# A change to a kernel

A Trainium2 kernel in raw Bass. Each change is traced through the code before it is run; then its result is given, and at the end why.

## The inputs

From the reference program:

~~~python
D_MODEL = 2048
BATCH = 1
SEQ = 256
DEPTH = 2
N_MIXERS = 4
HEAD_DIM = 128
GROUP_WIDTH = D_MODEL // N_MIXERS
MIX_WIDTH = N_MIXERS * GROUP_WIDTH
N_HEADS = GROUP_WIDTH // HEAD_DIM
Q_BLOCK = 128
ROPE_THETA = 10000.0
RMS_EPS = 1e-6
NEG_INF = -1e30
CMP_LEN = 32
CMP_STRIDE = 16
CMP_HIDDEN = HEAD_DIM
SEL_LEN = 64
SEL_TOPN = 16
WINDOW = 512
FORCED_BONUS = 1e6
MLA_Q_RANK = 384
MLA_KV_RANK = 128
MLA_NOPE = 128
MLA_ROPE = 64
MLA_V = 128
IN_WIDTH = sum(width for _, width in IN_SPLITS)
DEPTH_2 = 1
HEAD_DIM_2 = 64
A_HEADS = 8
A_WIDTH = A_HEADS * HEAD_DIM_2
DILATED_PAIRS = ((128, 1), (512, 4), (2048, 16))
B_WIDTH = 512
CONV_WIDTH = 31
C_Q_HEADS = 16
C_KV_HEADS = 2
C_WIDTH = C_Q_HEADS * HEAD_DIM_2
C_WINDOW = 128
MIX_WIDTH_2 = A_WIDTH + B_WIDTH + C_WIDTH
IN_WIDTHS = (A_WIDTH, A_WIDTH, A_WIDTH,
             B_WIDTH, B_WIDTH,
             C_WIDTH, C_KV_HEADS * HEAD_DIM_2, C_KV_HEADS * HEAD_DIM_2)
IN_WIDTH_2 = sum(IN_WIDTHS)
BLOCK = 128
EPS = 1e-6
def setup_inputs(seed=0):
    out = dict(first_inputs(seed))
    for name, value in second_inputs(seed + 1).items():
        if name != "x":
            out[name + "_2"] = value
    return out
def setup_inputs(seed=0):
    import zlib
    import numpy as np
    out = dict(_drawn_inputs(seed))
    spreads = {}
    factors = {'nsa_cmp_pos_k': 22.356,
     'nsa_cmp_pos_v': 6.719,
     'mla_q_norm_g': 8.0,
     'mla_kv_norm_g': 7.518,
     'norm1_g_2': 8.0,
     'a_q_g_2': 8.0,
     'a_k_g_2': 8.0,
     'conv_b_2': 25.149,
     'conv_ln_g_2': 45.393,
     'conv_ln_b_2': 43.131,
     'c_q_g_2': 8.0,
     'c_k_g_2': 8.0,
     'c_sinks_2': 149.316,
     'norm2_g_2': 6.082}
    for name, (base, spread) in spreads.items():
        noise = np.random.default_rng([zlib.crc32(name.encode()), seed]).standard_normal(out[name].shape)
        drawn = base * np.exp(spread * noise) if base else spread * noise
        out[name] = jnp.asarray(drawn.astype(out[name].dtype))
    for name, factor in factors.items():
        out[name] = (out[name] * factor).astype(out[name].dtype)
    return out
~~~

## The kernel

This version passes the check below. Parts that the changes do not touch are left out, as marked.

~~~python
from contextlib import ExitStack
import numpy as np
import concourse.bass as bass
from concourse import mybir
P = 128
F32 = mybir.dt.float32
F32R = mybir.dt.float32r
BF16 = mybir.dt.bfloat16
ALU = mybir.AluOpType
ACT = mybir.ActivationFunctionType
AX = mybir.AxisListType.X
LAYERS = 2
DM = 2048
T = 256
TB = T // P
KT = DM // P
EPS = 1e-6
NEG = -1e30
H = 4
HD = 128
SCALE = HD ** -0.5
MLA_SCALE = (128 + 64) ** -0.5
CMP_LEN, CMP_STRIDE = 32, 16
# ... lines 24 to 27 left out
DFF = 5632
GN = 512
# ... lines 30 to 35 stand in the diff
    ("nsa_q", ((2048, 512),), "t"),
    ("nsa_win_small", ((3072, 268), (5388, 4), (6416, 64)), "t"),
# ... lines 38 to 63 left out
        self.pair, self.operand, self.ktiles, self.first, self.last = pair, operand, ktiles, first, last
# ... lines 65 to 78 left out
def output_slots_2():
    def both(pairs):
        return [output_unit("w_out_2", g, pair, 1, 4) for g in (0, 1) for pair in pairs]
    slots = [both((4, 5)), both((6, 7)), [], [], both((2, 3)), [], [], both((0, 1))]
    slots[0][2].after_mid = 15
    slots[1][0].after_mid = 16
    slots[7][0].after_mid = 22
# ... lines 86 to 94 left out
NSLOT_2 = len(SLOTS_2)
# ... lines 96 to 194 left out
def build(nc, d, out):
    with ExitStack() as ctx:
# ... lines 197 to 200 left out
        def sem(name):
            return ctx.enter_context(nc.semaphore(name))
# ... lines 203 to 206 left out
        xh = sb("xh", [P, KT, T], F32R)
        xl = sb("xl", [P, KT, T], F32R)
        small = sb("small", [P, 256])
        ident = sb("ident", [P, P])
        ident_b = sb("ident_b", [P, P], BF16)
        tri_up = sb("tri_up", [P, P])
# ... lines 213 to 216 left out
        cursor = [0]
        def cols(n):
# ... lines 219 to 225 stand in the diff
        cursor[0] = 64
        neg_max, den, factor = cols(8), cols(8), cols(8)
        branch = cols(24)
        row_ok = cols(2)
        fox_u, fox_sp = cols(8), cols(8)
        forget_b = cols(4)
        q_norm, kv_norm = cols(3), cols(1)
        col_bias = cols(16)
        hidT, hid_e = cols(2 * NCMP), cols(2 * NCMP)
        cmp_max, cmp_den, gate_0 = cols(8), cols(8), cols(8)
        block2_cursor = cursor[0]
        cursor[0] = 88
        gq_c, gk_c, gq_a, gk_a = cols(1), cols(1), cols(1), cols(1)
        conv_b, ln_g, ln_b = cols(4), cols(4), cols(4)
        sinks, neg_sinks, sink_e = cols(16), cols(16), cols(8)
        cursor[0] = max(cursor[0], block2_cursor)
        mh, ml = sb("mh", [P, KT, T], F32R), sb("ml", [P, KT, T], F32R)
        w1 = [sb("w1k", [P, CMP_LEN, HD]), sb("w1v", [P, CMP_LEN, HD])]
        xn, y = sb("xn", [P, TB, DM]), sb("y", [P, TB, DM])
# ... lines 245 to 263 left out
        bias = sb("bias", [P, 512])
# ... lines 265 to 272 left out
        pos_in = nc.alloc_sbuf_tensor_at("pos_in", [P, 2, HD], F32, offset=at["y"] + 14 * 1024 + 512)
        posT = nc.alloc_sbuf_tensor_at("posT", [P, 2, CMP_LEN], F32, offset=at["y"] + 15 * 1024 + 512)
        mh2, ml2 = sb("mh2", [P, KT, T], F32R), sb("ml2", [P, KT, T], F32R)
        xn2 = sb("xn2", [P, TB, DM])
        prob2, probT2 = sb("prob2", [P, 1536]), sb("probT2", [P, 1536])
# ... lines 278 to 288 left out
        conv_sq, conv_stat = sb("conv_sq", [P, 4, T]), sb("conv_stat", [P, 3, T])
        conv_raw = sb("conv_raw", [P, 512])
        ah, al = sb("ah", [P, FFN_KT, T], F32R), sb("al", [P, FFN_KT, T], F32R)
        xn3 = sb("xn3", [P, TB, DM])
        silu, act_a = sb("silu", [P, TB, 512]), sb("act", [P, TB, 512])
        psum = ctx.enter_context(nc.psum_tensor("psum", [P, 8, 512], F32))
        acc = [psum[:, 0:2, :], psum[:, 2:4, :]]
        accf = [a.rearrange("p b c -> p (b c)") for a in acc]
        st = psum[:, 4:8, :].rearrange("p b c -> p (b c)")
        all_banks = psum[:, :, :].rearrange("p b c -> p (b c)")
        raw_loaded = [sem(f"raw_loaded{i}") for i in range(RAW_SLOTS)]
        hi_done = sem("hi_done")
        lo_done = sem("lo_done")
        unit_used = sem("unit_used")
        stage_done = sem("stage_done")
        act_mid_done = sem("act_mid_done")
        dve_mid_done = sem("dve_mid_done")
        named = {}
        def s(name):
            if name not in named:
                named[name] = sem(name)
# ... lines 310 to 315 stand in the diff
        post_g_loaded = sem("post_g_loaded")
        block2_loads = sem("block2_loads")
        out_stored = sem("out_stored")
# ... lines 319 to 325 stand in the diff
        BIAS_DMAS = [len(GROUPS[g][1]) for g in BIAS_GROUPS]
# ... lines 327 to 353 left out
        def after(units, slots):
            return Place(LAYERS * LAYER_UNITS + units, LAYERS * NSLOT + slots,
                         [LAYERS * q + units // RAW_SLOTS for q in LAYER_PIECES], 1, True)
# ... lines 357 to 359 left out
        wait_passed = {name: sem(f"{name}_wait_passed") for name in ("sp", "pe", "act", "dve")}
        def stand_alone(eng, name):
            eng.sem_inc(wait_passed[name], 1)
        def load_unit(sp, place, n, unit, src):
            sp.wait_ge(lo_done, place.units + n + 1)
# ... lines 365 to 370 left out
        def split_high(place, n, unit):
# ... lines 372 to 375 left out
            act.activation(wh[:, n % SPLIT_SLOTS, 0:k, 0:unit.n], raw[:, n % RAW_SLOTS, 0:k, 0:unit.n],
                           ACT.Copy).then_inc(hi_done, 1)
        def split_low(place, n, unit):
# ... lines 379 to 381 left out
            dve.tensor_tensor(out=wl[:, n % SPLIT_SLOTS, 0:k, 0:unit.n], in0=raw[:, n % RAW_SLOTS, 0:k, 0:unit.n],
                              in1=wh[:, n % SPLIT_SLOTS, 0:k, 0:unit.n].bitcast(F32),
                              op=ALU.subtract).then_inc(lo_done, 1)
        def multiply(place, n, unit, operand=None):
            pe = nc.tensor
            if unit.after_mid is not None:
                pe.wait_ge(act_mid_done, place.slots + unit.after_mid + 2)
                pe.wait_ge(dve_mid_done, place.slots + unit.after_mid + 2)
            pe.wait_ge(lo_done, RAW_SLOTS + place.units + n + 1)
            ah_, al_ = operands[operand or unit.operand]
            slot, out_ = n % SPLIT_SLOTS, acc[unit.pair]
            for kk, kt in enumerate(unit.kts):
                first = unit.first and kk == 0
                last = unit.last and kk == len(unit.kts) - 1
                hi_w, lo_w = wh[:, slot, kk, 0:unit.n], wl[:, slot, kk, 0:unit.n]
                if unit.layout == "t":
                    for tb in range(TB):
# ... lines 399 to 402 left out
                        ins = pe.matmul(o, al_[:, kt, tok], hi_w, start=False, stop=last)
                else:
                    for j in range(H):
# ... lines 406 to 410 left out
                        ins = pe.matmul(o, hi_w[:, f], al_[:, kt, :], start=False, stop=last,
                                        skip_group_check=True)
            ins.then_inc(unit_used, 1)
        def pe_stage(place, h, stage):
            pe = nc.tensor
            pe.wait_ge(act_mid_done, place.slots + h + 1)
            pe.wait_ge(dve_mid_done, place.slots + h + 1)
# ... lines 418 to 420 left out
        def act_mid(place, h, mid):
            act = nc.scalar
            act.wait_ge(stage_done, place.slots + h + 2)
# ... lines 424 to 426 left out
        def dve_mid(place, h, mid):
            dve = nc.vector
            dve.wait_ge(stage_done, place.slots + h + 2)
            stand_alone(dve, "dve")
            mid()
            dve.drain().then_inc(dve_mid_done, 1)
# ... lines 433 to 449 left out
        def pe_values(terms, o, width=HD):
# ... lines 451 to 462 left out
        def act_softmax(place, name, p):
            act = nc.scalar
            act.wait_ge(s(name + "_max"), place.once)
            for blk, base, n in ((0, 1024, P), (1, 0, 256)):
                for h in range(4):
                    ins = act.activation(p[:, base + h * n:base + (h + 1) * n], st[:, base + h * n:base + (h + 1) * n],
                                         ACT.Exp, bias=neg_max[:, blk * 4 + h:blk * 4 + h + 1],
                                         accum_out=den[:, blk * 4 + h:blk * 4 + h + 1])
            act.drain().then_inc(s(name + "_exp"), 1)
        def dve_softmax(place, name):
# ... lines 473 to 476 left out
            dve.wait_ge(s(name + "_exp"), place.once)
            dve.reciprocal(factor, den)
            dve.drain()
        def act_copy_half(dst):
            nc.scalar.activation(dst[:, 0:1024], st[:, 0:1024], ACT.Copy)
# ... lines 482 to 496 left out
        def dve_rope(src, dst, tmp, cos, sin, m, half, parts=P):
# ... lines 498 to 502 left out
            dve.tensor_tensor(out=t4[:, :, 0, :], in0=s4[:, :, 1, :], in1=over(sin[:, 0, :], m), op=ALU.mult)
            dve.tensor_tensor(out=t4[:, :, 1, :], in0=s4[:, :, 0, :], in1=over(sin[:, 1, :], m), op=ALU.mult)
# ... lines 505 to 560 stand in the diff
                for tb in range(TB):
                    pe.transpose(st[:, bank * 512 + j * T + tb * P:bank * 512 + j * T + (tb + 1) * P],
                                 o[:, tb, j * P:(j + 1) * P], ident[:, :])
        def act_mix_high(place, name, hi, kt0, bank):
            nc.scalar.activation(hi[:, kt0:kt0 + 4, :].rearrange("p k t -> p (k t)"),
                                 st[:, bank * 512:bank * 512 + 1024], ACT.Copy).then_inc(s(name + "_mix_high"), 1)
        def dve_mix_low(place, name, hi, lo, kt0, bank):
            nc.vector.wait_ge(s(name + "_mix_high"), place.once)
# ... lines 569 to 588 left out
        @block.sync
# ... lines 590 to 595 stand in the diff
                    for unit in slot:
                        load_unit(sp, place, n, unit, layer_src(l))
# ... lines 598 to 615 left out
            sp.wait_ge(out_stored, 16 * 4)
        @block.gpsimd
# ... lines 618 to 625 stand in the diff
                      (row_ok, "c_row_ok"),
# ... lines 627 to 631 left out
            with pool.Fori(0, LAYERS) as l:
# ... lines 633 to 635 left out
                def mat(name):
                    return d[name][bass.ds(l, 1), :, :].rearrange("a k n -> (a k) n")
                pool.wait_ge(act_mid_done, place.slots + 1)
# ... lines 639 to 645 stand in the diff
                for i, c0 in enumerate((0, 512, 3852, 4364)):
                    load(col_bias[:, 4 * i:4 * i + 4],
# ... lines 648 to 650 left out
                def load_bias(i):
                    off = 0
                    for c0, w in GROUPS[BIAS_GROUPS[i]][1]:
# ... lines 654 to 673 stand in the diff
            pool.wait_ge(stage_done, place.slots + 1)
            load(norm_g, d["norm1_g_2"][0:1, :].rearrange("a (p t) -> (a p) t", t=KT), norm_g_loaded)
# ... lines 676 to 678 left out
            for dst, name in ((conv_b, "conv_b_2"), (ln_g, "conv_ln_g_2"), (ln_b, "conv_ln_b_2")):
                load(dst, d[name][0:1, :].rearrange("a (t p) -> p (a t)", p=P), block2_loads)
# ... lines 681 to 697 stand in the diff
                    pool.dma_start(out[:, bass.ds(i * (2 * GN) + g * GN, GN)].rearrange("(b p) n -> p b n", p=P),
                                   x[:, :, bass.ds(i * (2 * GN) + g * GN, GN)]).then_inc(out_stored, 16)
        @block.tensor
# ... lines 701 to 712 stand in the diff
                                         ident[:, :])
                    pe.wait_ge(layer_loads, 16 * LAYER_LOADS * place.once)
# ... lines 715 to 738 left out
                def nsa_compress_hidden():
                    pe.wait_ge(w1_loaded, 64 * place.once)
# ... lines 741 to 824 left out
                stages = {
# ... lines 826 to 834 left out
                    26: lambda: pe_turn_mix(o_mix["fox"], 0), 28: lambda: pe_turn_mix(o_mix["mla"], 0),
                }
# ... lines 837 to 848 stand in the diff
                    pe.transpose(st[:, 1536 + j * TAPS:1536 + (j + 1) * TAPS], conv_raw[0:TAPS, j * P:(j + 1) * P],
                                 ident[0:TAPS, 0:TAPS])
# ... lines 851 to 911 left out
            }
# ... lines 913 to 928 stand in the diff
                        pe_stage(pl, h, turn_act if h == 0 and not first else nothing)
# ... lines 930 to 933 left out
            pe.wait_ge(act_mid_done, down_place(0).slots + 1)
            pe.wait_ge(dve_mid_done, down_place(0).slots + 1)
# ... lines 936 to 941 left out
                            pe_stage(pl, g * DOWN_SLOTS + j // SLOT_UNITS, nothing)
# ... lines 943 to 950 stand in the diff
                    for unit in slots[h]:
                        split_high(place, n, unit)
                        n += 1
                    act_mid(place, h - 1, mids.get(h - 1, nothing))
# ... lines 955 to 961 stand in the diff
                def latent_squares():
                    act.wait_ge(s("latents"), place.once)
                    for tb in range(TB):
# ... lines 965 to 971 stand in the diff
                        act.activation(cT[:, j, :], st[:, j * T:(j + 1) * T], ACT.Copy,
                                       scale=q_norm[:, j:j + 1] if j < 3 else kv_norm)
# ... lines 974 to 978 left out
                def small_nonlinear():
                    act.wait_ge(s("small_group"), place.once)
# ... lines 981 to 987 left out
                def compressed_and_mla_softmax():
                    act.wait_ge(s("cmp_shifted"), place.once)
                    p = prob_c[:, :, :, :].rearrange("p b h n -> p (b h n)")
                    act.activation(p, p, ACT.Exp).then_inc(s("cmp_exp"), 1)
# ... lines 992 to 1000 left out
                def biased_features(pair, dst, b0):
                    for h in range(H):
                        act.activation(dst[:, h, :], accf[pair][:, h * T:(h + 1) * T], ACT.Identity,
                                       bias=col_bias[:, b0 + h:b0 + h + 1])
                def gate_exp(name):
                    act.wait_ge(s(name + "_gate"), place.once)
                    act.activation(gate_e[:, :, :], gate_z[:, :, :], ACT.Exp, scale=-1.0)\
                        .then_inc(s(name + "_gate_exp"), 1)
                def output_squares(g):
                    for tb in range(TB):
# ... lines 1011 to 1016 stand in the diff
                    1: latent_squares, 2: latents_turned,
# ... lines 1018 to 1033 left out
                    22: lambda: act_copy_half(probT),
                    23: lambda: gate_exp("sb"), 24: high("nsa", NSA_KT),
# ... lines 1036 to 1045 stand in the diff
            def squares(pair, n):
                act.activation(tmp2[:, :, 0:n], acc[pair][:, :, 0:n], ACT.Square)
# ... lines 1048 to 1053 stand in the diff
                act_softmax(place, name, prob2)
                if sink:
                    act.activation(sink_e, sink_e, ACT.Exp).then_inc(s(name + "_sink"), 1)
            def conv_gate_exp():
                act.activation(tmp2[:, :, :], acc[1], ACT.Exp, scale=-1.0).then_inc(s("b_gate_exp2"), 1)
            def conv_input():
                act.activation(conv_h[:, :, PAD:PAD + T], st[:, 0:1024].rearrange("p (c t) -> p c t", c=4), ACT.Copy)\
                    .then_inc(s("conv_h2"), 1)
# ... lines 1062 to 1067 stand in the diff
                act.wait_ge(s("conv_out2"), 1)
                act.activation(mh2[:, 4:8, :], conv_y[:, :, :], ACT.Copy).then_inc(s("conv_high2"), 1)
            def flat(t):
                return t.rearrange("p a b -> p (a b)")
            slots_with_mids(place, SLOTS_2, {
# ... lines 1073 to 1084 left out
                13: lambda: (head_squares("ak2", 0, 512), softmax("c14", True)),
                14: lambda: act_copy_half(probT2),
# ... lines 1087 to 1097 stand in the diff
            act_operand(place, "second3", LAYERS + 2)
            def act_turned(i):
                act.activation(flat(ah[:, :, :])[:, bass.ds((i - 1) * 1024, 1024)], st[:, 0:1024], ACT.Copy)\
                    .then_inc(ffn_high, 1)
            def gate_part(i):
                act.activation(flat(silu[:, :, :]), accf[0], ACT.Exp, scale=-1.0).then_inc(ffn_exp, 1)
# ... lines 1104 to 1131 left out
        def _(dve):
            def tt(out_, in0, in1, op):
                return dve.tensor_tensor(out=out_, in0=in0, in1=in1, op=op)
            def flat(t):
                return t.rearrange("p a b -> p (a b)")
            dve.sem_inc(lo_done, RAW_SLOTS)
# ... lines 1138 to 1146 stand in the diff
                    for unit in slots[h]:
                        split_low(place, n, unit)
# ... lines 1149 to 1156 stand in the diff
                dve.reciprocal(e, e)
                dve.drain()
            with dve.Fori(0, LAYERS) as l:
# ... lines 1160 to 1168 left out
                    bias_after[g] = total
                def biased(g, parts):
# ... lines 1171 to 1183 stand in the diff
                            dve.tensor_scalar(out=c[:, tb, a:b], in0=c[:, tb, a:b],
                                              scalar1=rstd[:, 2 * tb + i:2 * tb + i + 1], scalar2=None, op0=ALU.mult)
                def keys_and_compressed_tokens():
# ... lines 1187 to 1197 left out
                def hidden_silu():
                    dve.wait_ge(s("hidden_exp"), place.once)
# ... lines 1200 to 1208 left out
                def small_group():
# ... lines 1210 to 1221 left out
                    dve.wait_ge(s("small_nonlinear"), place.once)
# ... lines 1223 to 1240 left out
                def softmaxes_of_mla_and_compressed():
# ... lines 1242 to 1248 left out
                    dve.wait_ge(s("cmp_exp"), place.once)
# ... lines 1250 to 1256 left out
                def sb_softplus():
                    dve.wait_ge(s("sb_softplus"), place.once)
# ... lines 1259 to 1272 left out
                def gate(name, g):
# ... lines 1274 to 1277 left out
                    dve.wait_ge(s(name + "_gate_exp"), place.once)
# ... lines 1279 to 1282 left out
                def output_group(g):
                    dve.wait_ge(s("y_squares"), 4 * (place.once - 1) + g + 1)
# ... lines 1285 to 1300 stand in the diff
                    3: keys_and_compressed_tokens, 4: compressed_blocks, 5: hidden_silu, 6: compressed_keys,
                    7: small_group, 8: nsa_ropes, 9: nsa_turned, 10: softmaxes_of_mla_and_compressed,
# ... lines 1303 to 1327 left out
            assert sum(taps_at.values()) == TAPS
            done = [0]
            def head_norm(name, pair, n, dst):
                m = TB * n // 64
# ... lines 1332 to 1340 stand in the diff
                       bc(rstd[:, tb * m // 2:(tb + 1) * m // 2], 64), ALU.mult)
            def kv_group():
# ... lines 1343 to 1372 left out
            def conv_taps(h):
                dve.wait_ge(s("conv_h2"), 1)
                for j in range(done[0], done[0] + taps_at[h]):
                    for ct in range(4):
                        src, w = conv_h[:, ct, j:j + T], conv_wT[:, ct, j:j + 1]
# ... lines 1378 to 1390 left out
            def conv_centre():
# ... lines 1392 to 1399 stand in the diff
                for ct in range(4):
                    dve.tensor_scalar(out=conv_y[:, ct, :], in0=conv_y[:, ct, :], scalar1=ln_g[:, ct:ct + 1],
                                      scalar2=ln_b[:, ct:ct + 1], op0=ALU.mult, op1=ALU.add)
# ... lines 1403 to 1411 left out
            def add_output(*groups):
# ... lines 1413 to 1418 stand in the diff
                5: lambda: (softmax_sinks("c00", 0), dve.tensor_copy(u[:, :, :], acc[0])),
# ... lines 1420 to 1422 left out
                9: lambda: (small_out(o_c[0], 4), head_norm("cq12", 0, 512, split_heads(cqn)), conv_taps(9)),
                10: lambda: (dve_mix_low(place, "c0", mh2, ml2, 8, 2), conv_taps(10)),
                11: lambda: (head_norm("aq2", 1, 512, split_heads(aqn)), dve.drain(), softmax_sinks("c10", 8),
# ... lines 1426 to 1432 left out
                17: lambda: (dve.tensor_scalar(out=conv_stat[:, 0, :], in0=st[:, 1536:1536 + T], scalar1=1.0 / 512,
                                               scalar2=None, op0=ALU.mult), dve.drain(), conv_centre(),
                             dve_softmax(place, "a0")),
                18: lambda: (dve_copy_half(probT2), conv_finish()),
# ... lines 1437 to 1443 stand in the diff
            for n in range(SLOT_UNITS):
                split_low(ffn_place(0), n, units[n])
            dve_operand(place, "second3", LAYERS + 2)
            def act_low(i):
                dve.wait_ge(ffn_high, i)
                part = bass.ds((i - 1) * 1024, 1024)
# ... lines 1450 to 1475 left out
            def down_out(i, g):
                part = bass.ds(i * (2 * GN) + g * GN, GN)
# ... lines 1478 to 1534 left out
~~~

## The check

Each version is built for the chip and then run in the instruction-level simulator with its race detector on. The run must end, and the outputs must be finite and agree with the reference within bounds. A version can fail by a data race, a semaphore race, a deadlock, NaN or inf, wrong values, a read of memory that it has not written, or a refusal by the build. The simulator fills memory that was never written with NaN and refuses most reads of bytes that still belong to an earlier tile.

## Change 1, to the kernel above

~~~diff
--- before.py
+++ after.py
@@ -30,6 +30,7 @@
 RAW_SLOTS = 4
 SPLIT_SLOTS = 4
 SLOT_UNITS = 4
+QUARTERS = 4
 GROUPS = (
     ("mla_c", ((5904, 512),), "t"),
     ("nsa_cmp_sel", ((2560, 512),), "t"),
@@ -219,7 +220,7 @@
             cursor[0] += n
             assert cursor[0] <= 256
             return small[:, cursor[0] - n:cursor[0]]
-        one, minus_one, minus_half = cols(1), cols(1), cols(1)
+        one, minus_one, eps = cols(1), cols(1), cols(1)
         pow_in, rstd = cols(16), cols(16)
         norm_g = cols(16)
         assert cursor[0] < 64
@@ -310,6 +311,8 @@
             return named[name]
         consts_loaded = sem("consts_loaded")
         x_loaded = sem("x_loaded")
+        ident_loaded = sem("ident_loaded")
+        x_ready = sem("x_ready")
         layer_loads = sem("layer_loads")
         w1_loaded = sem("w1_loaded")
         bias_loaded = sem("bias_loaded")
@@ -319,7 +322,7 @@
         norm_g_loaded = sem("norm_g_loaded")
         ffn_high = sem("ffn_high")
         ffn_exp = sem("ffn_exp")
-        N_CONSTS = 15
+        N_CONSTS = 14
         LAYER_LOADS = 3 + 4 + 2 + 2
         BLOCK2_LOADS = 8 + 3 + 3 + 1
         BIAS_GROUPS = [g for g, (_, _, layout) in enumerate(GROUPS) if layout == "t"]
@@ -505,56 +508,57 @@
             dve.drain()
             dve.tensor_tensor(out=dst, in0=dst, in1=tmp, op=ALU.add)
             dve.drain()
-        def pool_power(place, name, n):
-            pool = nc.gpsimd
-            pool.wait_ge(s(name + "_ms"), place.once)
-            pool.tensor_tensor(out=rstd[:, 0:n], in0=pow_in[:, 0:n], in1=minus_half.to_broadcast([P, n]),
-                               op=ALU.pow).then_inc(s(name + "_rstd"), 1)
-        def act_norm(place, name, buf, update_wait):
+        def act_rstd(out_, sums, width):
             act = nc.scalar
-            act.wait_ge(*update_wait)
+            act.activation(out_, sums, ACT.Ln, scale=1.0 / width, bias=eps)
+            act.drain()
+            act.activation(out_, out_, ACT.Exp, scale=-0.5)
+        def act_norm(place, name, buf, x_updates):
+            act = nc.scalar
             for tb in range(TB):
+                act.wait_ge(x_ready, x_updates + tb + 1)
                 act.activation(buf[:, tb, :], x[:, tb, :], ACT.Square, accum_out=pow_in[:, tb:tb + 1])
-            act.drain().then_inc(s(name + "_sumsq"), 1)
+                act.drain()
+                act_rstd(rstd[:, tb:tb + 1], pow_in[:, tb:tb + 1], DM)
+                act.drain().then_inc(s(name + "_rstd"), 1)
         def dve_norm(place, name, buf):
             dve = nc.vector
-            dve.wait_ge(s(name + "_sumsq"), place.once)
-            dve.tensor_scalar(out=pow_in[:, 0:2], in0=pow_in[:, 0:2], scalar1=1.0 / DM, scalar2=EPS,
-                              op0=ALU.mult, op1=ALU.add).then_inc(s(name + "_ms"), 1)
-            dve.wait_ge(s(name + "_rstd"), place.once)
             for tb in range(TB):
-                ins = dve.tensor_scalar(out=buf[:, tb, :], in0=x[:, tb, :], scalar1=rstd[:, tb:tb + 1],
-                                        scalar2=None, op0=ALU.mult)
-            ins.then_inc(s(name + "_scaled"), 1)
+                dve.wait_ge(s(name + "_rstd"), TB * (place.once - 1) + tb + 1)
+                dve.tensor_scalar(out=buf[:, tb, :], in0=x[:, tb, :], scalar1=rstd[:, tb:tb + 1],
+                                  scalar2=None, op0=ALU.mult).then_inc(s(name + "_scaled"), 1)
         def pe_norm(place, name, buf):
             pe = nc.tensor
-            pe.wait_ge(s(name + "_scaled"), place.once)
-            for kt in range(KT):
-                for tb in range(TB):
+            for tb in range(TB):
+                pe.wait_ge(s(name + "_scaled"), TB * (place.once - 1) + tb + 1)
+                for kt in range(KT):
                     pe.transpose(all_banks[:, kt * T + tb * P:kt * T + (tb + 1) * P],
                                  buf[:, tb, :].rearrange("p (c t) -> p t c", t=KT)[:, kt, :], ident[:, :])
-            pe.drain().then_inc(s(name + "_turned"), 1)
+                    if tb == TB - 1 and kt % (KT // QUARTERS) == KT // QUARTERS - 1:
+                        pe.drain().then_inc(s(name + "_turned"), 1)
         def act_operand(place, name, gains):
             act = nc.scalar
             act.wait_ge(norm_g_loaded, 16 * gains)
-            act.wait_ge(s(name + "_turned"), place.once)
-            for kt in range(KT):
-                ins = act.activation(xh[:, kt, :], all_banks[:, kt * T:(kt + 1) * T], ACT.Copy,
-                                     scale=norm_g[:, kt:kt + 1])
-                if kt == KT // 2 - 1:
-                    ins.then_inc(s(name + "_high_half"), 1)
-            ins.then_inc(s(name + "_high"), 1)
+            for q in range(QUARTERS):
+                act.wait_ge(s(name + "_turned"), QUARTERS * (place.once - 1) + q + 1)
+                for kt in range(q * KT // QUARTERS, (q + 1) * KT // QUARTERS):
+                    ins = act.activation(xh[:, kt, :], all_banks[:, kt * T:(kt + 1) * T], ACT.Copy,
+                                         scale=norm_g[:, kt:kt + 1])
+                ins.then_inc(s(name + "_high"), 1)
         def dve_operand(place, name, gains):
             dve = nc.vector
             dve.wait_ge(norm_g_loaded, 16 * gains)
-            dve.wait_ge(s(name + "_high_half"), place.once)
-            for kt in range(KT):
-                if kt == KT // 2:
-                    dve.wait_ge(s(name + "_high"), place.once)
-                ins = dve.scalar_tensor_tensor(out=xl[:, kt, :], in0=all_banks[:, kt * T:(kt + 1) * T],
-                                               scalar=norm_g[:, kt:kt + 1], in1=xh[:, kt, :].bitcast(F32),
-                                               op0=ALU.mult, op1=ALU.subtract)
-            ins.then_inc(s(name + "_operand"), 1)
+            for q in range(QUARTERS):
+                dve.wait_ge(s(name + "_high"), QUARTERS * (place.once - 1) + q + 1)
+                for kt in range(q * KT // QUARTERS, (q + 1) * KT // QUARTERS):
+                    ins = dve.scalar_tensor_tensor(out=xl[:, kt, :], in0=all_banks[:, kt * T:(kt + 1) * T],
+                                                   scalar=norm_g[:, kt:kt + 1], in1=xh[:, kt, :].bitcast(F32),
+                                                   op0=ALU.mult, op1=ALU.subtract)
+                ins.then_inc(s(name + "_operand"), 1)
+        def pe_first_operand(place, name, n):
+            if n < KT // 2 and n % (KT // 2 // QUARTERS) == 0:
+                q = n // (KT // 2 // QUARTERS)
+                nc.tensor.wait_ge(s(name + "_operand"), QUARTERS * (place.once - 1) + q + 1)
         def pe_turn_mix(o, bank):
             pe = nc.tensor
             for j in range(4):
@@ -590,6 +594,9 @@
         def _(sp):
             def layer_src(l):
                 return lambda unit, c0, w: weight_src(unit, l, c0, w)
+            for tb in range(TB):
+                sp.dma_start(x[:, tb, :], d["x"][0, tb * P:(tb + 1) * P, :]).then_inc(x_loaded, 16)
+            sp.dma_start(ident[:, :], d["c_ident"]).then_inc(ident_loaded, 16)
             with sp.Fori(0, LAYERS) as l:
                 place, n = in_layer(l), 0
                 for slot in LAYER_SLOTS:
@@ -618,8 +625,7 @@
         def _(pool):
             def load(dst, src, signal):
                 pool.dma_start(dst, src, allow_slow_non_contiguous=True).then_inc(signal, 16)
-            load(x[:, :, :], d["x"][0, :, :].rearrange("(b p) n -> p b n", p=P), x_loaded)
-            consts = [(ident[:, :], "c_ident"), (ident_b[:, :], "c_ident_b"), (tri_up[:, :], "c_tri_up"),
+            consts = [(ident_b[:, :], "c_ident_b"), (tri_up[:, :], "c_tri_up"),
                       (neg_tri[:, :], "c_neg_tri"), (causal_b[:, :], "c_causal_b"),
                       (strict_t_b[:, :], "c_strict_t_b"), (keep_t_b[:, :], "c_keep_t_b"), (cos_t[:, :, :], "c_cos"),
                       (sin_t[:, :, :, :], "c_sin"), (cos_m[:, :, :], "c_cos_m"), (sin_m[:, :, :, :], "c_sin_m"),
@@ -639,7 +645,6 @@
                 pool.wait_ge(dve_mid_done, place.slots + 1)
                 pool.wait_ge(stage_done, place.slots + 1)
                 load(norm_g, row("pre_norm_g").rearrange("a (p t) -> (a p) t", t=KT), norm_g_loaded)
-                pool_power(place, "pre", 2)
                 load(q_norm, row("mla_q_norm_g").rearrange("a (t p) -> p (a t)", p=P), layer_loads)
                 load(kv_norm, row("mla_kv_norm_g").rearrange("a (t p) -> p (a t)", p=P), layer_loads)
                 load(forget_b, row("fox_forget_bias").to_broadcast([P, 4]), layer_loads)
@@ -654,20 +659,18 @@
                         load(bias[:, off:off + w], row("b_in")[:, c0:c0 + w].to_broadcast([P, w]), bias_loaded)
                         off += w
                 load_bias(0)
-                pool.wait_ge(s("pre_turned"), place.once)
-                load(pos_in[0:CMP_LEN, 0, :], mat("nsa_cmp_pos_k"), layer_loads)
-                load(pos_in[0:CMP_LEN, 1, :], mat("nsa_cmp_pos_v"), layer_loads)
                 load(w1[0][:, :, :], mat("nsa_cmp_w1_k").rearrange("(j p) n -> p j n", p=P), w1_loaded)
                 load(w1[1][:, :, :], mat("nsa_cmp_w1_v").rearrange("(j p) n -> p j n", p=P), w1_loaded)
                 load(w2[:, 0, :], mat("nsa_cmp_w2_k"), w1_loaded)
                 load(w2[:, 1, :], mat("nsa_cmp_w2_v"), w1_loaded)
-                pool_power(place, "mla", 4)
+                pool.wait_ge(s("pre_turned"), QUARTERS * place.once)
+                load(pos_in[0:CMP_LEN, 0, :], mat("nsa_cmp_pos_k"), layer_loads)
+                load(pos_in[0:CMP_LEN, 1, :], mat("nsa_cmp_pos_v"), layer_loads)
                 for i in range(1, len(BIAS_GROUPS)):
                     pool.wait_ge(dve_mid_done, place.slots + 2 * BIAS_GROUPS[i - 1] + 3)
                     load_bias(i)
                     if BIAS_GROUPS[i] == 6:
                         load(post_g[:, :], row("post_norm_g").to_broadcast([P, DM]), post_g_loaded)
-                pool_power(place, "post", 2)
             place = after(0, 0)
             pool.wait_ge(act_mid_done, place.slots + 1)
             pool.wait_ge(dve_mid_done, place.slots + 1)
@@ -681,17 +684,10 @@
             load(sinks, d["c_sinks_2"][0:1, :].to_broadcast([P, 16]), block2_loads)
             load(mask_c[:, :], d["c_mask_c"], block2_loads)
             load(log_count[:, :], d["c_log_count"], block2_loads)
-            pool_power(place, "first2", 2)
-            pool.wait_ge(s("first2_turned"), place.once)
+            pool.wait_ge(s("first2_turned"), QUARTERS)
             load(conv_raw[0:TAPS, :], d["conv_w_2"][0, :, :], block2_loads)
-            pool.wait_ge(s("first2_operand"), 1)
+            pool.wait_ge(s("first2_operand"), QUARTERS)
             load(norm_g, d["norm2_g_2"][0:1, :].rearrange("a (p t) -> (a p) t", t=KT), norm_g_loaded)
-            for name, n in (("ck2", 4), ("cq02", 16), ("cq12", 16), ("aq2", 16), ("ak2", 16)):
-                pool_power(place, name, n)
-            pool.wait_ge(s("conv_var2"), 1)
-            pool.tensor_tensor(out=conv_stat[:, 2, :], in0=conv_stat[:, 1, :],
-                               in1=minus_half.to_broadcast([P, T]), op=ALU.pow).then_inc(s("conv_rstd2"), 1)
-            pool_power(place, "second3", 2)
             with pool.Fori(0, 2) as i:
                 for g in range(2):
                     pool.wait_ge(dve_mid_done, down_place(i).slots + (g + 1) * DOWN_SLOTS + 1)
@@ -701,12 +697,12 @@
         def _(pe):
             pe.sem_inc(unit_used, SPLIT_SLOTS)
             pe.sem_inc(stage_done, 1)
-            pe.wait_ge(consts_loaded, 16 * N_CONSTS)
+            pe.wait_ge(ident_loaded, 16)
             with pe.Fori(0, LAYERS) as l:
                 place = in_layer(l)
                 pe_norm(place, "pre", xn)
-                pe.wait_ge(s("pre_operand"), place.once)
                 def mla_turn_latents():
+                    pe.wait_ge(consts_loaded, 16 * N_CONSTS)
                     for j in range(4):
                         for tb in range(TB):
                             pe.transpose(st[:, j * T + tb * P:j * T + (tb + 1) * P], c[:, tb, j * P:(j + 1) * P],
@@ -837,12 +833,12 @@
                 n = 0
                 for h, slot in enumerate(LAYER_SLOTS):
                     for unit in slot:
+                        pe_first_operand(place, "pre", n)
                         multiply(place, n, unit)
                         n += 1
                     pe_stage(place, h, stages.get(h, nothing))
             place = after(0, 0)
             pe_norm(place, "first2", xn2)
-            pe.wait_ge(s("first2_operand"), 1)
             def turn_conv_weights():
                 pe.wait_ge(block2_loads, 16 * BLOCK2_LOADS)
                 for j in range(4):
@@ -913,16 +909,18 @@
             n = 0
             for h, slot in enumerate(SLOTS_2):
                 for unit in slot:
+                    pe_first_operand(place, "first2", n)
                     multiply(place, n, unit, "mix2" if unit.operand == "mix" else None)
                     n += 1
                 pe_stage(place, h, stages2.get(h, nothing))
             pe_norm(place, "second3", xn3)
-            pe.wait_ge(s("second3_operand"), 1)
             def turn_act():
                 pe_turn_mix(act_a, 0)
             def ffn_step(i, first):
                 pl = ffn_place(i)
                 for n, unit in enumerate(gate_up_units()):
+                    if first:
+                        pe_first_operand(after(0, 0), "second3", n)
                     multiply(pl, n, unit)
                     if n % SLOT_UNITS == SLOT_UNITS - 1:
                         h = n // SLOT_UNITS
@@ -943,8 +941,6 @@
         @block.scalar
         def _(act):
             act.sem_inc(act_mid_done, 1)
-            act.wait_ge(x_loaded, 16)
-            act.wait_ge(consts_loaded, 16 * N_CONSTS)
             def slots_with_mids(place, slots, mids):
                 n = len(slots[0])
                 for h in range(1, len(slots)):
@@ -955,7 +951,7 @@
                 act_mid(place, len(slots) - 1, mids.get(len(slots) - 1, nothing))
             with act.Fori(0, LAYERS) as l:
                 place = in_layer(l)
-                act_norm(place, "pre", xn, (dve_mid_done, place.slots + 1))
+                act_norm(place, "pre", xn, TB * (place.once - 1))
                 for n, unit in enumerate(LAYER_SLOTS[0]):
                     split_high(place, n, unit)
                 act_operand(place, "pre", place.once)
@@ -965,7 +961,11 @@
                         for i, (a, b) in enumerate(((0, 384), (384, 512))):
                             act.activation(st[:, tb * 512 + a:tb * 512 + b], c[:, tb, a:b], ACT.Square,
                                            accum_out=pow_in[:, 2 * tb + i:2 * tb + i + 1])
-                    act.drain().then_inc(s("latent_sumsq"), 1)
+                    act.drain()
+                    for i, width in ((0, 384), (1, 128)):
+                        part = slice(i, 4, 2)
+                        act_rstd(rstd[:, part], pow_in[:, part], width)
+                    act.drain().then_inc(s("mla_rstd"), 1)
                 def latents_turned():
                     act.wait_ge(layer_loads, 16 * LAYER_LOADS * place.once)
                     for j in range(4):
@@ -1011,6 +1011,10 @@
                         act.activation(st[:, tb * GN:(tb + 1) * GN], acc[g % 2][:, tb, :], ACT.Square,
                                        accum_out=den[:, 2 * g + tb:2 * g + tb + 1])
                     act.drain().then_inc(s("y_squares"), 1)
+                def output_rstd():
+                    act.wait_ge(s("post_sums"), place.once)
+                    act_rstd(rstd[:, 0:2], pow_in[:, 0:2], DM)
+                    act.drain().then_inc(s("post_rstd"), 1)
                 def high(name, kt0):
                     return lambda: act_mix_high(place, name, mh, kt0, 0)
                 slots_with_mids(place, LAYER_SLOTS, {
@@ -1036,10 +1040,10 @@
                     25: lambda: (high("sb", SB_KT)(), gate_exp("fox")), 26: high("fox", FOX_KT),
                     27: lambda: gate_exp("mla"), 28: high("mla", MLA_KT),
                     29: lambda: output_squares(0), 31: lambda: output_squares(1), 33: lambda: output_squares(2),
-                    35: lambda: output_squares(3),
+                    35: lambda: (output_squares(3), output_rstd()),
                 })
             place = after(0, 0)
-            act_norm(place, "first2", xn2, (dve_mid_done, place.slots + 1))
+            act_norm(place, "first2", xn2, TB * LAYERS)
             for n, unit in enumerate(SLOTS_2[0]):
                 split_high(place, n, unit)
             act_operand(place, "first2", LAYERS + 1)
@@ -1048,6 +1052,10 @@
             def head_squares(name, pair, n):
                 squares(pair, n)
                 act.drain().then_inc(s(name + "_squares"), 1)
+                act.wait_ge(s(name + "_sums"), 1)
+                m = TB * n // 64
+                act_rstd(rstd[:, 0:m], pow_in[:, 0:m], 64)
+                act.drain().then_inc(s(name + "_rstd"), 1)
             def turned_scaled(dst, gain):
                 act.activation(dst, st[:, 0:dst.free_size()], ACT.Copy, scale=gain)
             def softmax(name, sink=False):
@@ -1062,6 +1070,9 @@
             def conv_square():
                 act.wait_ge(s("conv_centred2"), 1)
                 act.activation(conv_sq[:, :, :], conv_y[:, :, :], ACT.Square)
+            def conv_rstd():
+                act_rstd(conv_stat[:, 2, :], st[:, 1536:1536 + T], 512)
+                act.drain().then_inc(s("conv_rstd2"), 1)
             def conv_silu():
                 act.wait_ge(s("conv_normed2"), 1)
                 act.activation(conv_sq[:, :, :], conv_sq[:, :, :], ACT.Exp, scale=-1.0).then_inc(s("conv_exp2"), 1)
@@ -1087,11 +1098,11 @@
                 15: lambda: turned_scaled(flat(aqT[:, :, :]), gq_a),
                 16: lambda: (act_mix_high(place, "c1", mh2, 12, 2), turned_scaled(flat(akT[:, :, :]), gk_a)),
                 17: lambda: (softmax("a0"), conv_square()),
-                18: lambda: (act_copy_half(probT2), conv_silu()),
+                18: lambda: (conv_rstd(), act_copy_half(probT2), conv_silu()),
                 19: lambda: softmax("a4"), 20: lambda: act_copy_half(probT2),
                 22: lambda: act_mix_high(place, "a", mh2, 0, 0),
             })
-            act_norm(place, "second3", xn3, (dve_mid_done, place.slots + NSLOT_2 + 1))
+            act_norm(place, "second3", xn3, TB * (LAYERS + 1))
             units = gate_up_units()
             for n in range(SLOT_UNITS):
                 split_high(ffn_place(0), n, units[n])
@@ -1138,9 +1149,11 @@
             dve.sem_inc(dve_mid_done, 1)
             dve.memset(one, 1.0)
             dve.memset(minus_one, -1.0)
-            dve.memset(minus_half, -0.5)
+            dve.memset(eps, EPS)
             dve.drain()
-            dve.wait_ge(consts_loaded, 16 * N_CONSTS)
+            for tb in range(TB):
+                dve.wait_ge(x_loaded, 16 * (tb + 1))
+                dve.sem_inc(x_ready, 1)
             def slots_with_mids(place, slots, mids):
                 n = len(slots[0])
                 for h in range(1, len(slots)):
@@ -1149,8 +1162,6 @@
                         n += 1
                     dve_mid(place, h - 1, mids.get(h - 1, nothing))
                 dve_mid(place, len(slots) - 1, mids.get(len(slots) - 1, nothing))
-            def mean_square(dst, src, width):
-                dve.tensor_scalar(out=dst, in0=src, scalar1=1.0 / width, scalar2=EPS, op0=ALU.mult, op1=ALU.add)
             def sigmoid_from_exp(e):
                 dve.tensor_scalar(out=e, in0=e, scalar1=1.0, scalar2=None, op0=ALU.add)
                 dve.drain()
@@ -1171,13 +1182,9 @@
                     dve.wait_ge(bias_loaded, 16 * ((place.once - 1) * BIAS_TOTAL + bias_after[g]))
                     dve_evacuate_biased(g % 2, parts)
                 def latents():
+                    dve.wait_ge(consts_loaded, 16 * N_CONSTS)
                     biased(0, [(0, 512, c[:, :, :])])
                     dve.drain().then_inc(s("latents"), 1)
-                    dve.wait_ge(s("latent_sumsq"), place.once)
-                    sums = pow_in[:, 0:4].rearrange("p (b i) -> p b i", i=2)
-                    mean_square(sums[:, :, 0], sums[:, :, 0], 384)
-                    mean_square(sums[:, :, 1], sums[:, :, 1], 128)
-                    dve.drain().then_inc(s("mla_ms"), 1)
                     dve.wait_ge(s("mla_rstd"), place.once)
                     for tb in range(TB):
                         for i, (a, b) in enumerate(((0, 384), (384, 512))):
@@ -1285,16 +1292,16 @@
                     dve.wait_ge(post_g_loaded, 16 * place.once)
                     tt(y[:, :, g * GN:(g + 1) * GN], acc[g % 2], over(post_g[:, g * GN:(g + 1) * GN], TB), ALU.mult)
                 def close_layer():
-                    output_group(3)
+                    dve.wait_ge(s("y_squares"), 4 * place.once)
                     dve.tensor_reduce(out=pow_in[:, 0:2], in_=den.rearrange("p (g b) -> p b g", b=TB), axis=AX,
                                       op=ALU.add)
+                    dve.drain().then_inc(s("post_sums"), 1)
+                    output_group(3)
                     dve.drain()
-                    mean_square(pow_in[:, 0:2], pow_in[:, 0:2], DM)
-                    dve.drain().then_inc(s("post_ms"), 1)
                     dve.wait_ge(s("post_rstd"), place.once)
                     for tb in range(TB):
                         dve.scalar_tensor_tensor(out=x[:, tb, :], in0=y[:, tb, :], scalar=rstd[:, tb:tb + 1],
-                                                 in1=x[:, tb, :], op0=ALU.mult, op1=ALU.add)
+                                                 in1=x[:, tb, :], op0=ALU.mult, op1=ALU.add).then_inc(x_ready, 1)
                 slots_with_mids(place, LAYER_SLOTS, {
                     1: latents,
                     2: lambda: dve.tensor_copy(flat(posT[:, :, :]), st[:, 1024:1024 + 2 * CMP_LEN]),
@@ -1332,9 +1339,7 @@
                 dve.wait_ge(s(name + "_squares"), 1)
                 dve.tensor_reduce(out=pow_in[:, 0:m].rearrange("p (b h) -> p b h", b=TB),
                                   in_=tmp2[:, :, 0:n].rearrange("p b (h c) -> p b h c", c=64), axis=AX, op=ALU.add)
-                dve.drain()
-                mean_square(pow_in[:, 0:m], pow_in[:, 0:m], 64)
-                dve.drain().then_inc(s(name + "_ms"), 1)
+                dve.drain().then_inc(s(name + "_sums"), 1)
                 dve.wait_ge(s(name + "_rstd"), 1)
                 for tb in range(TB):
                     tt(dst(tb), acc[pair][:, tb, 0:n].rearrange("p (h c) -> p h c", c=64),
@@ -1392,8 +1397,6 @@
                 tt(conv_y[:, :, :], conv_y[:, :, :], over(conv_stat[:, 0, :], 4), ALU.subtract)
                 dve.drain().then_inc(s("conv_centred2"), 1)
             def conv_finish():
-                mean_square(conv_stat[:, 1, :], st[:, 1536:1536 + T], 512)
-                dve.drain().then_inc(s("conv_var2"), 1)
                 dve.wait_ge(s("conv_rstd2"), 1)
                 tt(conv_y[:, :, :], conv_y[:, :, :], over(conv_stat[:, 2, :], 4), ALU.mult)
                 dve.drain()
@@ -1413,6 +1416,9 @@
                 for g in groups:
                     cols_ = slice(g * GN, (g + 1) * GN)
                     tt(x[:, :, cols_], acc[g % 2], x[:, :, cols_], ALU.add)
+            def last_output():
+                for tb in range(TB):
+                    tt(x[:, tb, 3 * GN:], acc[1][:, tb, :], x[:, tb, 3 * GN:], ALU.add).then_inc(x_ready, 1)
             slots_with_mids(place, SLOTS_2, {
                 1: kv_group,
                 3: lambda: head_norm("cq02", 1, 512, split_heads(cqn)),
@@ -1437,7 +1443,7 @@
                 19: lambda: (small_out(o_a, 0), dve_softmax(place, "a4")),
                 20: lambda: dve_copy_half(probT2), 21: lambda: small_out(o_a, 4),
                 22: lambda: dve_mix_low(place, "a", mh2, ml2, 0, 0),
-                23: lambda: add_output(0, 1), 25: lambda: add_output(2), 27: lambda: add_output(3),
+                23: lambda: add_output(0, 1), 25: lambda: add_output(2), 27: last_output,
             })
             dve_norm(place, "second3", xn3)
             units = gate_up_units()
~~~

### Trace

1. The hunks, in the diff's order.
- Constants: `QUARTERS = 4`.
- Columns of `small`: `minus_half` becomes `eps`.
- Semaphores: `ident_loaded` and `x_ready` are new; `N_CONSTS` goes from 15 to 14.
- Norm helpers: `pool_power` goes; `act_rstd` (Ln, then Exp) writes `rstd`; the norms run per `tb`, and the operand is built per quarter over all eight PSUM banks into `xh`, `xl`; `pe_first_operand` is new.
- sync: two DMAs into `x` on `x_loaded`, and `ident` on `ident_loaded`.
- gpsimd: loses the `x` and `ident` loads and every power; the `w1`/`w2` loads move ahead of the `pre_turned` wait.
- tensor: waits on `ident_loaded` first, `consts_loaded` in `mla_turn_latents`, operand waits per unit.
- scalar: loses its start waits; gains rstd for latents, output, heads and convolution.
- vector: memsets `eps`, relays `x_loaded` into `x_ready`, replaces the mean squares by `_sums` signals, signals `x_ready` per `tb` at each update of `x`.

2. Constants and columns. Three one-column names before, three after, so the cursor and `assert cursor[0] < 64` are unmoved. `eps` is written by `dve.memset(eps, EPS)` and drained before the first `dve.sem_inc(x_ready, 1)`. ScalarE reads it in `act_rstd`, reached only after `act.wait_ge(x_ready, x_updates + tb + 1)`. That closes it.

3. `N_CONSTS`. One entry, `ident`, leaves the list, and 15 − 1 = 14. Its semaphore gets one DMA, and PE waits `ident_loaded` ≥ 16, the full increment. VectorE waits for the rest in `latents`, PE in `mla_turn_latents`. No printed use of the other constants stands before those two.

4. Loading `x`. sync issues, for tb = 0 and 1:
`sp.dma_start(x[:, tb, :], d["x"][0, tb * P:(tb + 1) * P, :]).then_inc(x_loaded, 16)`.
No wait stands between the two, so both are in flight on one semaphore. Together they bring it to 32. VectorE runs `dve.wait_ge(x_loaded, 16 * (tb + 1))`: first ≥ 16, then ≥ 32.
Question: does ≥ 16 mean that `x[:, 0, :]` has landed? The destination has 128 partitions and the source 128 rows, so under the Trainium skill's DMA page k is 16, and each of 16 engines adds 1 when its own share lands. With 10 increments from the first DMA and 6 from the second, the value is 16 while six engines of the first still owe data. The same page gives this case: two DMAs in flight sharing one semaphore let the wait pass early, and it asks for one semaphore per in-flight slot. It also says that completion is not FIFO per issuing engine, so the shared sync queue does not mend it.

5. What follows the early wait. VectorE raises `x_ready` to 1, and ScalarE's `act.wait_ge(x_ready, 0 + 0 + 1)` passes. It then reads `x[:, 0, :]` in `ACT.Square`, possibly while that DMA still writes. The second wait, ≥ 32, is sound, but it comes after this read is released. The wait for 16 can be met by different increments: a semaphore race, with a possible data race behind it. The old code had one `x` DMA and a wait of 16, which was exact.

6. Other DMA waits touched. `w1_loaded` is waited at `64 * place.once`, four DMAs per layer, the whole total. `norm_g_loaded` loads stand apart: the second-norm load comes after `pool.wait_ge(s("first2_operand"), QUARTERS)`. No partial wait is found there. The moved `w1` loads follow the layer's three start waits; whatever else their bytes hold cannot be told, as the allocation lines are left out.

7. `x_ready` counts. Two increments at the start, two per layer, two in `last_output`: 2, 4, 6, 8. Layer 0 waits 1 and 2; layer 1 waits 3 and 4; `first2` waits 5 and 6 from `TB * LAYERS` = 4; `second3` waits 7 and 8 from `TB * (LAYERS + 1)` = 6. All agree, and VectorE is the only incrementer.

8. Early start of the norm beside a finishing update. After `x_ready` for tb 0, ScalarE may write `rstd[:, 0:1]` while VectorE updates tb 1 with `rstd[:, 1:2]`. Different columns. For `second3`, VectorE may still read `acc[1][:, 1, :]`; PE transposes into those banks only after `scaled`, and `dve_norm` comes after the `dve.drain()` closing `dve_mid`. Closed.

9. Quarters. Quarter q covers kt 4q to 4q+3, 1024 columns, two banks: q = 0 is banks 0–1, q = 3 is banks 6–7. PE signals after kt 3, 7, 11 and 15 of tb 1, each by a drain, giving 1 to 4 in layer 0 and 5 to 8 in layer 1. ScalarE and VectorE follow quarter by quarter, so a quarter's readers and PE's next writes are in different banks. `pe_first_operand` waits at n = 0, 2, 4, 6 for q = 0 to 3. Does a first matmul hit a bank still being read? With the first group in `acc[0]`, banks 0–1 are free once quarter 0's operand exists. The units' `kts` and pairs are in left-out lines, so this holds as far as the printed condition shows.

10. The rstd handshakes. Latents: VectorE signals `latents`, ScalarE squares, takes roots and signals `mla_rstd`, VectorE waits once per layer. Output: VectorE waits `y_squares` 4·once, reduces, signals `post_sums`; ScalarE, past `output_squares(3)`, answers with `post_rstd`. No cycle.
Heads: ScalarE waits `_sums` inside its mid. At slot 11 VectorE's `head_norm("aq2", …)` precedes its softmax, so ScalarE is answered. VectorE's entry for slot 13 is left out, so the order there stays undetermined.

11. `conv_rstd` reads `st[:, 1536:1792]`, bank 7, and writes `conv_stat[:, 2, :]`; VectorE waits `conv_rstd2` before reading it. The span of `dve_copy_half` is not printed, so an overlap on bank 7 is neither shown nor excluded.

12. Weighing. The fault in step 4 is met first, at the start of the kernel, and is present in the program on every schedule: two unordered DMAs feed `x_loaded`, and VectorE waits for half the sum. The data race on `x[:, 0, :]` is its consequence. The undetermined points in steps 10 and 11 come much later. The forecast is a semaphore race on `x_loaded`.

Verdict before the run: it fails with a semaphore race (chance of passing: 9 in 100).

### Result

The version failed with a semaphore race.

~~~text
SemaphoreRace: DVE (I-11345) waits for semaphore $111 x_loaded >= 16, which can be met by SP (I-156) (incremented it to 16) and also by SP (I-157) (incremented it to 32): on hardware the wait may pass after either.
~~~

## Trying a fix

Step 4 found this fault. In the message SP's I-156 and I-157 are the two `x` DMAs, the increments to 16 and 32, and DVE's I-11345 is its wait for `x_loaded` >= 16. A repair needs one semaphore per DMA.

~~~diff
--- before.py
+++ after.py
@@ -311,5 +311,5 @@
             return named[name]
         consts_loaded = sem("consts_loaded")
-        x_loaded = sem("x_loaded")
+        x_loaded = [sem(f"x_loaded{tb}") for tb in range(TB)]
         ident_loaded = sem("ident_loaded")
         x_ready = sem("x_ready")
@@ -596,5 +596,5 @@
                 return lambda unit, c0, w: weight_src(unit, l, c0, w)
             for tb in range(TB):
-                sp.dma_start(x[:, tb, :], d["x"][0, tb * P:(tb + 1) * P, :]).then_inc(x_loaded, 16)
+                sp.dma_start(x[:, tb, :], d["x"][0, tb * P:(tb + 1) * P, :]).then_inc(x_loaded[tb], 16)
             sp.dma_start(ident[:, :], d["c_ident"]).then_inc(ident_loaded, 16)
             with sp.Fori(0, LAYERS) as l:
@@ -1153,5 +1153,5 @@
             dve.drain()
             for tb in range(TB):
-                dve.wait_ge(x_loaded, 16 * (tb + 1))
+                dve.wait_ge(x_loaded[tb], 16)
                 dve.sem_inc(x_ready, 1)
             def slots_with_mids(place, slots, mids):
~~~

Each wait now asks for the full 16 of a semaphore that only one DMA raises, so only the landing of `x[:, tb, :]` can meet it, and `x_ready` passes that on. One more semaphore is used, which likely fits in the 256 on the core, of which some are reserved. The failure may have hidden a later fault: the moved `w1` loads rest on an allocation that is left out, and the order of VectorE's slot 13 is not printed. A pass is still more likely than not. Chance of passing: 74 in 100.

The patched version passed the check.

The run confirms that a full wait per DMA ends the semaphore race, and it met no other fault; the patched version was not run on a chip. The patch cures the fault and gives up one more semaphore, while the start on `tb` 0 before `tb` 1 has landed stays. "A repair needs one semaphore per DMA" is too strong: waiting for 32 before the first `x_ready` would also be exact, at the cost of that overlap.

## Why change 1 failed

A wait for at least a count is safe when each increment that it does not count is ordered after the wait or after the increments that it counts. The second `x` DMA's increment is ordered after neither, as two DMAs in flight are not ordered by their shared queue. The checker's message says that either DMA can meet the wait, and the Trainium skill's DMA page gives the hardware ground. Before the change, one DMA supplied the whole count that ScalarE waited for.

A run on a chip could give wrong values: an early pass raises `x_ready`, and ScalarE may square part of `x[:, 0, :]` before it arrives. That page reports stale reads of this shape on trn2; this kernel was not run on a chip.

The trace in hindsight. The forecast was right, and steps 4 and 5 decided it. One line of step 1 is false: "signals `x_ready` per `tb` at each update of `x`". `add_output` also updates `x` and raises nothing; of the updates, only those in `close_layer` and `last_output` signal, as step 7 itself counts. The doubts of steps 6, 9, 10 and 11 rested on left-out lines. The failing run does not settle them. The patched version leaves those places as they were and passed, so in the simulator none of them was a fault.

To carry over. When one load is split into several DMAs that are in flight together, check that no wait asks for part of a semaphore they share; the first piece's count can be filled by the second.
